# A change to a kernel

A Trainium2 kernel in raw Bass. Each change is traced through the code before it is run; then its result is given, and at the end why.

## The inputs

From the reference program:

~~~python
D_MODEL = 1024
BATCH = 1
SEQ = 512
DEPTH = 2
CHUNK = 64
Q_BLOCK = 128
HEAD_DIM = 64
N_HEADS_DIFF = 4
DIFF_V_DIM = 2 * HEAD_DIM
N_HEADS_SB = 8
N_HEADS_FOX = 8
W_DIFF = N_HEADS_DIFF * DIFF_V_DIM
W_SB = N_HEADS_SB * HEAD_DIM
W_FOX = N_HEADS_FOX * HEAD_DIM
D_MIX = W_DIFF + W_SB + W_FOX
ROT_DIM = HEAD_DIM // 4
ROPE_THETA = 500000.0
NORM_EPS = 1e-6
IN_SPLITS = [W_DIFF, W_DIFF, W_DIFF, W_DIFF,
             W_SB, W_SB, W_SB, W_SB,
             W_FOX, W_FOX, W_FOX, W_FOX,
             N_HEADS_FOX]
D_IN = sum(IN_SPLITS)
GRID_W = 64
CTX_LEN = 256
N_MIXERS = 4
EPS = 1e-6
NEG_INF = -1e30
F32 = jnp.float32
HY_ORDER = 2
HY_SHORT = 3
HY_EMB = 33
HY_FFN = 64
HY_FAST_DECAY = 0.3
HY_SLOW_DECAY = 1.5
HY_TARGET = 1e-2
HY_SHIFT = 0.05
SW_HQ = 16
SW_HKV = 4
SW_REP = SW_HQ // SW_HKV
SW_HD = 64
SW_WINDOW = 128
SW_BLOCK = SW_WINDOW
ROPE_BASE = 10000.0
GD_H = 8
GD_DK = 128
GD_DV = 128
GD_QK = GD_H * GD_DK
GD_V = GD_H * GD_DV
GD_CONV = 3
GD_CHUNK = 64
def setup_inputs(seed=0):
    out = dict(first_inputs(seed))
    for name, value in second_inputs(seed + 1).items():
        if name != "x":
            out[name + "_2"] = value
    return out
def setup_inputs(seed=0):
    import zlib
    import numpy as np
    out = dict(_drawn_inputs(seed))
    spreads = {}
    factors = {'diff_subln': 3.566,
     'ctx_2': 4.753,
     'ada_b_2': 3.944,
     'norm1_w_2': 8.0,
     'norm2_w_2': 39.707,
     'final_norm_w_2': 8.675,
     'hy_b_in_2': 7.938,
     'hy_short_b_2': 7.566,
     'hy_ffn_b1_2': 5.915,
     'hy_ffn_b2_2': 4.331,
     'hy_sin_freq_2': 8.0,
     'hy_b_out_2': 64.0,
     'sw_sink_2': 8.0}
    for name, (base, spread) in spreads.items():
        noise = np.random.default_rng([zlib.crc32(name.encode()), seed]).standard_normal(out[name].shape)
        drawn = base * np.exp(spread * noise) if base else spread * noise
        out[name] = jnp.asarray(drawn.astype(out[name].dtype))
    for name, factor in factors.items():
        out[name] = (out[name] * factor).astype(out[name].dtype)
    return out
~~~

## The kernel

This version passes the check below. Parts that the changes do not touch are left out, as marked.

~~~python
from contextlib import ExitStack
import math
import numpy as np
import concourse.bass as bass
from concourse import mybir
F32 = mybir.dt.float32
BF16 = mybir.dt.bfloat16
U32 = mybir.dt.uint32
ALU = mybir.AluOpType
ACT = mybir.ActivationFunctionType
AX_X = mybir.AxisListType.X
P = 128
D = 1024
KD = D // P
T = 512
TC = 256
DEPTH = 2
# ... lines 18 to 23 left out
TWO_PI = 2 * math.pi
WSLOTS = 6
# ... lines 26 to 36 left out
N_LV = _cols(LAYER_COLS, [("g_pre", KD), ("g_post", KD), ("subln", 1), ("lam_vec", 4), ("f_bias", 1),
                          ("lam_init", 1), ("one_minus", 1), ("ada_b", 48)])
N_GV = _cols(GLOBAL_COLS, [("norm1", 2 * KD), ("norm2", 2 * KD), ("final", KD),
# ... lines 40 to 53 left out
    two = lambda a: np.concatenate([a, a], axis=0)
# ... lines 55 to 62 left out
    for n, L in (("l", T), ("c", TC)):
        half = L // 2
# ... lines 65 to 78 left out
        tt = np.linspace(0.0, 1.0, L, dtype=np.float32)[:, None]
# ... lines 80 to 96 left out
    def take(self, n):
        a = self.at
        self.at += n
        return a
# ... lines 101 to 111 left out
        self.counts = {}
        self.last = None
        sems.phase = 0
    def mark(self, sem=None):
        sem = sem or f"{self.name}_step"
        self.counts[sem] = self.counts.get(sem, 0) + 1
        self.last = (self.sems[sem], self.counts[sem])
        return self.sems[sem]
def end_phase(A):
    if A.last:
        A.e.wait_ge(*A.last)
    if A.sems.phase:
        A.e.wait_ge(A.sems["cleared"], A.sems.phase)
    A.e.sem_inc(A.sems["arrived"], 1)
    A.sems.phase += 1
    A.e.wait_ge(A.sems["arrived"], 3 * A.sems.phase)
    A.counts = {}
    A.last = None
# ... lines 130 to 145 left out
def build(nc, a, out):
    with ExitStack() as ctx:
        S = Sems()
# ... lines 149 to 152 left out
        S["w_used"] = ctx.enter_context(nc.semaphore("w_used"))
# ... lines 154 to 168 left out
        ID_, ON_, GV_, LV_, LS_, MOD_ = (total.take(P), total.take(P), total.take(N_GV), total.take(N_LV),
# ... lines 170 to 172 left out
        AR_ = total.at
        AR_END = 57040
        M = ctx.enter_context(nc.sbuf_tensor("mem", [P, AR_END], F32))
        ps = ctx.enter_context(nc.psum_tensor("ps", [P, 8, 512], F32))
        def v(at, *dims, p=P, p0=0):
            n = int(np.prod(dims))
            x = M[p0:p0 + p, at:at + n]
            if len(dims) == 2:
                x = x.rearrange("p (a b) -> p a b", b=dims[1])
            if len(dims) == 3:
                x = x.rearrange("p (a b c) -> p a b c", b=dims[1], c=dims[2])
            return x
# ... lines 185 to 196 left out
        MISC = v(MISC_, 96)
# ... lines 198 to 200 left out
        def gv(name, i=0, n=1, p=P):
            at = GV_ + GLOBAL_COLS[name][0] + i
            return M[0:p, at:at + n]
# ... lines 204 to 212 left out
        mm = nc.tensor.matmul
        tr = nc.tensor.transpose
        act = nc.scalar.activation
        tt, ts, stt = nc.vector.tensor_tensor, nc.vector.tensor_scalar, nc.vector.scalar_tensor_tensor
# ... lines 217 to 235 left out
            def get(self, extra=0):
                s = self.get_half(extra)
                self.get_half(extra + 1)
                return s
            def next(self, halves=2):
                self.n += halves
            def done(self, pe, halves=2):
                self.e.wait_ge(*pe.last)
                self.e.sem_inc(S["w_used"], halves)
                self.n += halves
        N_HYB = 2 * (12 + 3)
        MOD_SLOTS = 24
        MOD_FIRST = 20
        H_PHASES = 3
# ... lines 250 to 252 left out
        BEFORE_FIRST = DEPTH * N_HYB + sum(HY_SLOTS)
        FIRST_RING = [(BEFORE_FIRST + i) % WSLOTS for i in range(WSLOTS)] + list(range(WSLOTS + 2, WSLOTS + 7)) + [LATE, WSLOTS + 1]
        FIRST_OPEN = PHASES_TO_SWA - 2
        PLACE = [n % 4 for n in range(DEPTH * N_HYB)] + [n % WSLOTS for n in range(DEPTH * N_HYB, BEFORE_FIRST)]
# ... lines 257 to 268 left out
        LANDED, FREED, seen = [], [], {}
# ... lines 270 to 313 left out
        def act_norm(A, src, sq, rs, n, bank, turn, loads=(), summed=False):
# ... lines 315 to 328 left out
        def pe_sums(bank, x, start, stop, at=0):
            groups = x.shape[-1] // P
            rows = P // groups
# ... lines 332 to 335 left out
        def pe_spread(A, rs, n, banks, at=0):
            rows = P // (n // P)
            for g, bank in enumerate(banks):
                m = mm(ps[:, bank, at:at + P], ONES[rows * g:rows * g + 1, :], rs[rows * g:rows * g + 1, 0:P],
                       start=True, stop=True)
            m.then_inc(A.mark("spread"), 1)
# ... lines 342 to 345 left out
        def pe_norm(A, sq, rs, n, bank, turn, banks=None):
            for k in range(KD):
                A.e.wait_ge(S["squares_v" if k % 2 else "squares"], (turn - 1) * 4 + k // 2 + 1)
                m = pe_sums(bank, sq[:, k, :], k == 0, k == KD - 1)
            m.then_inc(A.mark("stat"), 1)
            if banks:
                A.e.wait_ge(S["inverted"], turn)
                pe_spread(A, rs, n, banks)
# ... lines 354 to 366 left out
        RIGHT = [v(RIGHT_ + i * 1024, 4, 256) for i in range(4)]
        LEFT = [v(at, 4, P) for at in [HT_ + 4096 + i * 512 for i in range(4)] + [LEFT_, LEFT_ + 512]]
        WIDE_LEFT = [v(at, 4, 256) for at in (HT_ + 4096, HT_ + 5120, LEFT_)]
# ... lines 370 to 381 left out
        HK = [(kind, which, t) for kind in range(3) for which in "qkvg" for t in range(4)]
        SEVEN = [4 * c + t for c in (1, 3, 4, 5, 7, 8, 9, 11) for t in (0, 2)]
# ... lines 384 to 425 left out
        def quarter(s, t, i, j):
            return Wc[s][:, 4 * j:4 * j + 4, (t + i) * P:(t + i + 1) * P]
        def right(i, j):
            return HTL[:, 4 * i:4 * i + 4, 256 * j:256 * j + 256]
        def left(pair, i):
            return LEFT[(4 * pair + i) % 6]
        def pool_hyb_proj(A, l):
            gp = nc.gpsimd.tensor_tensor
# ... lines 434 to 444 left out
            for j in BLOCKS:
# ... lines 446 to 452 left out
                else:
                    pair = SEVEN.index(j)
                    x, places = [left(pair, i) for i in range(4)], [((4 * pair + i) % 6,) for i in range(4)]
                    w = lambda i, k: quarter(s, t, i, k)
                SUMS = ((w(1, 0), w(1, 1), ALU.add, 2), (x[0], w(0, 0), ALU.subtract, 1),
# ... lines 458 to 465 left out
        def pe_seven(A, l, j, s):
            first = 4 * BLOCKS.index(j)
            if j in SEVEN_V:
                SL = [WIDE_LEFT[i] for i in (1, 2, 0, 2)]
                w = lambda i, k: wide_quarter(s, i, k)
            else:
                SL = [left(SEVEN.index(j), i) for i in range(4)]
                w = lambda i, k: quarter(s, j % 4, i, k)
            PRODUCTS = ((w(0, 0), right(0, 0), 0), (SL[1], RIGHT[1], 2), (SL[0], RIGHT[0], 0), (SL[2], RIGHT[2], 3),
# ... lines 475 to 502 left out
        def act_seven_last(A, l, j):
            if HK[j][1] in "gq":
                fn, scale = {"g": (ACT.Silu, 1.0), "q": (ACT.Copy, 0.125)}[HK[j][1]]
# ... lines 506 to 508 left out
        def dve_seven(A, l, j):
            def add(out, unit, x, sem="product_read"):
                A.e.wait_ge(S["product"], PRODUCT_NO[unit])
                tt(out, seven(l, unit), x, ALU.add).then_inc(A.mark(sem), 1)
            for unit in products_of(j):
                _, i, u = unit
                C = corners(j, u)
# ... lines 516 to 761 left out
        HEADS = [(kind, pair) for kind in range(3) for pair in range(4)]
        UN = [(kind, pair, i) for kind, pair in HEADS for i in range(NQ)]
# ... lines 764 to 770 left out
        def pe_attn(A):
            for s in range(len(UN) + LAG):
                if s < len(UN):
                    kind, pair, i = UN[s]
# ... lines 775 to 788 left out
                if s >= LAG:
                    u = s - LAG
                    kind, pair, i = UN[u]
                    done = u - 1 if kind == 0 else u
# ... lines 793 to 805 left out
        def pe_pv(A, hh):
            kind, pair = HEADS[hh]
# ... lines 808 to 818 left out
        def act_attn(A):
            mxn = 0
            for s in range(len(UN) + LAG):
                if s >= LAG:
                    u = s - LAG
                    kind, pair, i = UN[u]
# ... lines 825 to 830 left out
                    src = ps[:, b:b + n, 0:(i + 1) * P].rearrange("p c (j q) -> p c j q", q=P)
                    act(dst, src, ACT.Copy).then_inc(A.mark("turned_out"), 1)
                if s < len(UN):
                    kind, pair, i = UN[s]
# ... lines 835 to 850 left out
        def dve_attn(A):
            def evac_o(hh):
                kind, pair = HEADS[hh]
# ... lines 854 to 862 left out
            for s in range(len(UN) + LAG + 1):
                if s < len(UN):
                    kind, pair, i = UN[s]
# ... lines 866 to 871 left out
                if 1 <= s <= len(UN):
                    u = s - 1
                    kind, pair, i = UN[u]
# ... lines 875 to 951 left out
        def pe_post_stat(A, k):
# ... lines 953 to 956 left out
            if k == KD - 1:
                m.then_inc(A.mark("stat"), 1)
# ... lines 959 to 962 left out
        def act_hyb_out(A, l):
            if l == DEPTH - 1:
                A.e.dma_start(CT, a["ctx"]).then_inc(S["const_in"], 16)
# ... lines 966 to 968 left out
            A.e.wait_ge(S["stat"], 1)
# ... lines 970 to 974 left out
            A.e.wait_ge(S["stat"], 2)
            act_root(A, RS[:, 0:P], ps[:, 0, 0:P], D)
            for k in range(KD):
                A.e.wait_ge(S["b_ready"], k + 1)
                act(SQ[:, k, :], XT[:, k, :], ACT.Square).then_inc(A.mark("squares"), 1)
                if l + 1 < DEPTH:
                    gain = LS_ + (l + 1) * N_LV + LAYER_COLS["g_pre"][0] + k
                    act(EARLY[:, k, :], XT[:, k, :], ACT.Copy, scale=M[:, gain:gain + 1]).then_inc(A.mark("f_ready"), 1)
            if l == DEPTH - 1:
                A.e.wait_ge(S["const_in"], 16)
            end_phase(A)
        def dve_hyb_out(A):
# ... lines 987 to 989 left out
            for h in range(4):
                q = blocks(QT[:, h, :])
                stt(q, q, SMALL[:, 8:9], spread(HEAD_BANKS, h * P), ALU.mult, ALU.mult).then_inc(A.mark(), 1)
                A.e.wait_ge(*A.last)
                tt(GT[:, h, :], GT[:, h, :], QT[:, h, :], ALU.mult).then_inc(A.mark("h_ready"), 1)
# ... lines 995 to 999 left out
            for k in range(KD):
                stt(blocks(YS[:, k, :]), blocks(YS[:, k, :]), lv("g_post", k), spread(POST_BANKS), ALU.mult, ALU.mult)\
                    .then_inc(A.mark(), 1)
                scaled = A.last
                if k:
                    tt(XT[:, k - 1, :], XT[:, k - 1, :], YS[:, k - 1, :], ALU.add).then_inc(A.mark("b_ready"), 1)
                A.e.wait_ge(*scaled)
            tt(XT[:, KD - 1, :], XT[:, KD - 1, :], YS[:, KD - 1, :], ALU.add).then_inc(A.mark("b_ready"), 1)
            end_phase(A)
        def side(n):
            return (T, XT, HTL) if n == 0 else (TC, CT, v(HT_ + KD * T, KD, TC))
        def act_mod_norm(A, n, sq, rs, layer, which, turn, bank=7, loads=(), summed=False):
            L, X, H = side(n)
            act_norm(A, X, sq, rs, L, bank, turn, loads, summed)
            for k in range(KD):
                A.e.wait_ge(S["scaled"], (turn - 1) * KD + k + 1)
                act(H[:, k, :], H[:, k, :], ACT.Identity, bias=mod(layer, which, k, n)).then_inc(A.mark("h_ready"), 1)
        def dve_mod_norm(A, n, sq, rs, layer, which, norm, turn, banks, summed=False):
            L, X, H = side(n)
            sc = v(MOD_ + layer * 96, 48, 2)[:, (which + 1) * KD:(which + 2) * KD, n]
            g = MISC[:, 40:48]
            if not summed:
                dve_squares(A, X, sq)
            stt(g, sc, 1.0, gv(norm, layer * KD, KD), ALU.add, ALU.mult).then_inc(A.mark(), 1)
            dve_invert(A, rs, turn)
            A.e.wait_ge(S["spread"], turn)
            for k in range(KD):
                stt(blocks(H[:, k, :]), blocks(X[:, k, :]), g[:, k:k + 1], spread(banks), ALU.mult, ALU.mult)\
                    .then_inc(A.mark("scaled"), 1)
            A.e.wait_ge(*A.last)
        ym = Map(AR_)
# ... lines 1031 to 1036 stand in the diff
        HEP, HEM, HOM, HOP = 2, 3, 1, 0
        FILTER_OF = (HEP, HEM, HOM, HOP)
        DATA_OF = (0, 1, 1, 0)
        class Hy:
            def __init__(s, n):
# ... lines 1042 to 1045 left out
                s.norm_banks = ((2, 3, 4, 5), (2, 3))[n]
                s.ne = L // P // 2
                s.U3_ = U3_ + 4096 * n
                s.U3 = v(s.U3_, 24, L)
                s.FWD = v(FWD_, 4, s.ne * s.H).rearrange("p a (t f) -> p a t f", f=s.H)
                s.INV = v(INV_, 4, s.ne * (s.H + 1)).rearrange("p a (f t) -> p a f t", t=s.H + 1)
                s.SIN_DC = v(INV_ + 2 * s.ne * (s.H + 1), s.H + 2)
                s.HE = v(HE_, 4, s.ne * 512).rearrange("p a (t n) -> p a t n", n=512)
                s.H2, s.HR = v(H2_, L + 1), v(HR_, L + 1)
                other = (HT_, HT_ + 2048)[n]
                s.KS = [v(KS_, 4 * s.ne, 512), v(other, 4 * s.ne, 512)]
# ... lines 1057 to 1063 stand in the diff
        CX_HE = [v(at, 4, 512) for at in (HE_, HE_ + 2048)]
        CX_FOLD = v(INV_ + 516, 8, TC // 2).rearrange("p (a b) t -> p a b t", a=2)
        OUT_TMP = [v(U3_ + 10240 + 512 * i, 512) for i in range(4)]
        W3_AT, FB_AT = (W3_, FWD_ + 512), (FB_, FWD_ + 1024)
        OUT_BIAS, OUT_BIAS_C = MISC[:, 48:56], MISC[:, 24:32]
        def window_slot(e, y, n, j):
            at = DEPTH * N_HYB + sum(HY_SLOTS[:y.n]) + 12 + n * y.ne + j
            e.wait_ge(S[f"w_in{PLACE[at]}"], LANDED[at])
            return v(SLOT_AT[PLACE[at]], 4, 512)
        def load_filter_out(e, sem, n, at=0):
            c, o = UNITS[n]
            for d in range(2):
                lo = o * 2048 + d * 1024 + c * 512
                e.dma_start(v(W3_AT[at], 512, p=64, p0=64 * d), a["hy_ffn_w3_2"][:, lo:lo + 512]).then_inc(sem, 16)
            e.dma_start(v(FB_AT[at], 512, p=1), a["hy_filter_bias_2"][o:o + 1, c * 512:(c + 1) * 512]).then_inc(sem, 16)
        def pe_filter(A, y, j, m, bank, at=0):
            r = 64 * (m % 2)
            lo = j * P
            h = (y.H2, y.H2, y.HR, y.HR)[m]
# ... lines 1083 to 1094 stand in the diff
            ra, rb, rc, rd = (y.HE[:, m, j, :] for m in range(4))
            x0, x1 = y.Q[:, 0, :], y.Q[:, 1, :]
            A.e.wait_ge(*A.last)
            if half == 0:
                tt(x0, ra, rb, ALU.add).then_inc(A.mark(), 1)
                tt(x1, ra, rb, ALU.subtract).then_inc(A.mark(), 1)
                A.e.wait_ge(*A.last)
                tt(ra, rc, rd, ALU.add).then_inc(A.mark(), 1)
                tt(rb, rc, rd, ALU.subtract).then_inc(A.mark(), 1)
            else:
                tt(rc, x0, ra, ALU.add).then_inc(A.mark(), 1)
                tt(rd, x0, ra, ALU.subtract).then_inc(A.mark(), 1)
# ... lines 1107 to 1119 stand in the diff
            for j in range(24):
                A.e.wait_ge(S["psum_full"], j + 1)
                if j >= 2:
                    A.e.wait_ge(S["dve_out"], j - 1)
                if j == 0:
                    A.e.wait_ge(S["d_ready"], 1)
                act(y.UT[j % 2][:, 1:L + 1], ps[:, j % 4, 0:L], ACT.Identity, bias=gv("hy_b_in", j)).then_inc(A.mark("act_out"), 1)
# ... lines 1127 to 1144 stand in the diff
                    s = st.get()
                if j >= 4:
                    A.e.wait_ge(S["act_out"], j - 3)
                for k in range(KD):
                    if j == 0:
                        A.e.wait_ge(S["h_ready"], k + 1)
                    m = mm(ps[:, j % 4, 0:L], Wc[s][:, k, (j % 4) * P:(j % 4 + 1) * P], H[:, k, :],
                           start=(k == 0), stop=(k == KD - 1))
                    if k == 0 and j % 4 == 0 and j:
                        m.then_inc(S["w_used"], 2)
                m.then_inc(A.mark("psum_full"), 1)
                if j == 0:
                    A.e.wait_ge(S["const_in"], 16 * 5)
                    mm(ps[0:64, 6, 0:L], v(FB_, 64, p=33), v(HR_, L, p=33), start=True, stop=True).then_inc(A.mark("e_ready"), 1)
                if j == 1:
                    A.e.wait_ge(S["c_ready"], 1)
                    mm(ps[:, 5, 0:L], v(FB_ + 64, P, p=64), v(H2_, L, p=64), start=True, stop=True).then_inc(A.mark("e_ready"), 1)
                for t in range(y.ne):
                    if j == FILTER_AT[t]:
                        if t == 0:
                            A.e.wait_ge(S["const_in"], 16 * 8)
                            A.e.wait_ge(S["i_ready"], 1)
                        for m in range(4):
                            if t:
                                A.e.wait_ge(S["filter_used"], m + 1)
                            pe_filter(A, y, t, m, 4 + m)
                if j == 23:
                    st.done(A)
                elif j % 4 == 3:
                    st.next()
            end_phase(A)
        FILTER_AT = (17, 19)
        MAGIC = 1.5 * 2.0 ** 23
# ... lines 1178 to 1211 stand in the diff
            for j in range(24):
                u, o = y.UT[j % 2], y.U3[:, j, :]
                A.e.wait_ge(S["act_out"], j + 1)
                ts(o, u[:, 1:L + 1], gv("hy_sw", 24 + j), gv("hy_sb", j), ALU.mult, ALU.add).then_inc(A.mark(), 1)
                A.e.wait_ge(*A.last)
                stt(o, u[:, 0:L], gv("hy_sw", j), o, ALU.mult, ALU.add).then_inc(A.mark(), 1)
                A.e.wait_ge(*A.last)
                stt(o, u[:, 2:L + 2], gv("hy_sw", 48 + j), o, ALU.mult, ALU.add).then_inc(A.mark("dve_out"), 1)
                for t in range(y.ne):
                    if j == FILTER_AT[t] + 1:
                        dve_filter(A, y, 0, t, 4 * t, 4)
                        dve_filter_fold(A, y, t, 0)
                        dve_filter_fold(A, y, t, 1)
            end_phase(A)
        LAST = len(UNITS) - 1
        def pe_hy_b(A, y, st):
            ne = y.ne
            def spectrum(n):
                A.e.wait_ge(S["filter_folded"], ne * n)
                A.e.sem_inc(S["w_used"], ne)
# ... lines 1232 to 1242 left out
            def filters(n):
                A.e.wait_ge(S["filter_in"], 48 * n)
                for j in range(ne):
                    for m in range(4):
                        if j:
                            A.e.wait_ge(S["filter_used"], 4 * (ne * (n - 1) + j - 1) + m + 1)
                        else:
                            A.e.wait_ge(S["act_out"], 4 * ne * n - 3 + m)
                        pe_filter(A, y, j, m, m)
            def turn(n):
                A.e.wait_ge(S["data_folded"], n + 1)
                for j in range(2 * ne):
                    A.e.wait_ge(S["filter_used" if n < LAST else "act_out"], 4 * ne * (n + 1) - 3 + j)
# ... lines 1256 to 1258 left out
            def data(n):
                c, o = UNITS[n]
                A.e.wait_ge(S["turned_out"], 2 * ne * (n + 1))
                for i in range(2 * ne):
                    if n and i < 2:
                        A.e.wait_ge(S["o_out"], 4 * n - 1 + i)
                    if i >= 2:
                        A.e.wait_ge(S["product_read"], 2 * ne * n + i - 1)
# ... lines 1267 to 1272 left out
                    m.then_inc(A.mark("c_ready"), 1)
            def inverse(n):
                KS = y.KS[n % 2]
                for b in range(4):
# ... lines 1277 to 1279 left out
                    if b == 0:
                        A.e.wait_ge(S["product_read"], 2 * ne * (n + 1) - 1)
                    if b >= 2:
                        A.e.wait_ge(S["o_out"], 4 * n + b - 1)
                    for i in range(2 * ne):
# ... lines 1285 to 1288 left out
                        sine, lo, hi = (y.SIN_DC, 0, y.H + 2) if i == 0 else (y.INV[:, 2 + kind, g, 1:], 1, y.H + 1)
# ... lines 1290 to 1303 left out
        def act_hy_b(A, y):
            ne = y.ne
            load_filter_out(A.e, S["filter_in"], 1)
            for n in range(-1, LAST + 1):
                if n < LAST:
# ... lines 1309 to 1311 left out
                    for i in range(4 * ne):
                        A.e.wait_ge(S["psum_full"], 4 * ne * (n + 1) + i + 1)
                        act(KS[:, i, :], ps[:, i % 4, :], ACT.Copy,
                            scale=gv("dft_" + y.tag, 0 if i in (0, 2 * ne) else 1)).then_inc(A.mark("act_out"), 1)
# ... lines 1316 to 1396 left out
        def pe_ctx_b(A, st):
            H = CX.H
# ... lines 1399 to 1416 left out
                A.e.sem_inc(S["w_used"], 1)
# ... lines 1418 to 1481 left out
        def act_ctx_b(A):
            H = CX.H
# ... lines 1484 to 1523 left out
        def dve_ctx_b(A):
            L, H = CX.L, CX.H
# ... lines 1526 to 1613 left out
        def pool_ctx_b(A):
            gp = nc.gpsimd.tensor_tensor
# ... lines 1616 to 1629 left out
        one = Map(AR_)
# ... lines 1631 to 1642 left out
        class Moe:
# ... lines 1644 to 1701 left out
            def plan(s):
# ... lines 1703 to 1708 left out
                for e in range(N_EXP):
                    pair = e // 2
# ... lines 1711 to 1747 left out
        def dve_top(A, m_, n, row, turn, done, after_rounds=None, after_count=None):
# ... lines 1749 to 1791 left out
        def pe_gate_stat(A, m_, z, ks, ready):
            L, _, H = side(z)
            rows = P // (L // P)
# ... lines 1795 to 1832 left out
        def pe_gate_rows(A, z, groups, done):
            H = side(z)[2]
# ... lines 1835 to 1865 left out
        def dve_gate_gain(A, m_):
            for z in m_.sides:
                scale = v(MOD_ + 96 * m_.layer, 48, 2)[:, 4 * KD:5 * KD, z]
# ... lines 1869 to 1883 left out
            nc.vector.tensor_copy(RINV[z], turned[:, :, 0]).then_inc(A.mark("e_ready"), 1)
# ... lines 1885 to 2207 left out
        def act_second_gate(A, m_):
            H = side(0)[2]
# ... lines 2210 to 2293 left out
        def act_aux(A, m_, spot):
            for n in m_.spots.get(spot, ()):
# ... lines 2296 to 2300 left out
                if kind == "x" and m_.ctx:
                    u, half = j // 2, j % 2
# ... lines 2303 to 2307 left out
                elif kind == "x":
                    for d in range(2):
                        ins = act(m_.XS[i % 2][:, 2 * j + d, :, 0:CAP_L],
                                  ps[:, bank, m_.wide * d:m_.wide * (d + 1)].rearrange("p (e s) -> p e s", s=CAP_L), ACT.Identity,
                                  bias=m_.shift(2 * j + d, 0))
                        ins.then_inc(A.mark("aux_act" if d else None), 1)
                elif kind == "xc":
                    for d in range(2):
                        ins = act(m_.XS[i % 2][:, 2 * j + d, :, CAP_L:],
                                  ps[:, bank, P * d:P * d + P].rearrange("p (e s) -> p e s", s=CAP_C), ACT.Identity,
                                  bias=m_.shift(2 * j + d, 1))
# ... lines 2319 to 2321 left out
        def dve_aux(A, m_, spot):
            for n in m_.spots.get(spot, ()):
# ... lines 2324 to 2332 left out
                elif kind == "i":
                    copy = nc.vector.tensor_copy
                    for u in range(2):
                        for r in range(2):
                            e, at = 4 * i + 2 * u + r, 18 * u
                            rows = ps[64 * r:64 * r + 64, bank, :]
# ... lines 2339 to 2463 left out
                    A.e.sem_inc(S["w_used"], 2)
# ... lines 2465 to 2529 left out
        def dve_moe_d(A, m_):
# ... lines 2531 to 2535 left out
            def product(e):
# ... lines 2537 to 2547 left out
            def scale(group):
# ... lines 2549 to 2621 left out
        def act_sw_a(A):
            e = A.e
            loads = ((v(AX_, 1024), a["k_axial"]), (v(OS_, 512), a["k_masks"]))
# ... lines 2625 to 2651 left out
        def pe_sw_a(A, st):
            pe_norm(A, SQW(T), v(RT2_, T), T, 7, 1, SW_BANKS[0])
            for j, (w, n, t) in enumerate(SWT):
                L, _, H = side(n)
# ... lines 2656 to 2703 left out
        def act_sw_rope(A, r):
            src = r if r < 8 else 8 + (r - 8) // 2
# ... lines 2706 to 2807 left out
        def act_sw_c(A):
            for s in range(len(SU) + SLAG):
# ... lines 2810 to 2822 left out
                if s < len(SU):
# ... lines 2824 to 2831 left out
                    for c in range(2):
                        act(PW[s % 4][:, c, 0:wd], score_cols(s, c, 0, wd), ACT.Exp,
                            bias=MISC[:, 32 + at + c:33 + at + c], accum_out=MISC[:, 40 + at + c:41 + at + c]).then_inc(A.mark(), 1)
                    act(MISC[:, 48 + at:50 + at], MISC[:, 48 + at:50 + at], ACT.Exp).then_inc(A.mark("probs"), 1)
            end_phase(A)
        def dve_sw_c(A):
            def evac_o(w):
                A.e.wait_ge(S["o_full"], w + 1)
                for h in range(2):
                    g, i, _ = SU[4 * w + 2 * h]
                    src = turn_bank(("out", w, 0))[64 * h:64 * h + 64].rearrange("p (a b q) -> p a b q", a=2, b=2)
# ... lines 2843 to 2877 left out
        def pe_final(A):
# ... lines 2879 to 2882 left out
            A.e.wait_ge(S["inverted"], 1)
            pe_spread(A, FINAL_RS, T, GATE_SPREAD, P)
        def act_final(A, m_):
# ... lines 2886 to 2889 left out
            A.e.wait_ge(S["stat"], 1)
# ... lines 2891 to 2900 left out
        def dve_final(A):
            dve_invert(A, FINAL_RS, 1)
            A.e.wait_ge(S["spread"], 1)
            for k in range(KD):
                stt(blocks(HTL[:, k, :]), blocks(XT[:, k, :]), gv("final", k), spread(GATE_SPREAD, P), ALU.mult, ALU.mult)\
                    .then_inc(A.mark("scaled"), 1)
            A.e.wait_ge(*A.last)
        MOES = [Moe(0), Moe(1)]
        @block.sync
        def _(sp):
# ... lines 2911 to 2916 left out
            for l in range(DEPTH):
                wi, wo = (a[n][bass.ds(l, 1)] for n in ("w_in", "w_out"))
                def project(c):
                    for half in range(2):
                        st.load(wi[:, 2 * c + half].rearrange("o p n -> (o p) n"))
# ... lines 2922 to 2927 left out
                for c in range(1, 12):
                    project(c)
                    for slot in range(DEPTH * MOD_SLOTS):
# ... lines 2931 to 2934 left out
            for y in HYENAS:
# ... lines 2936 to 2951 left out
        def _(e):
            A = Engine(e, "pe", S)
            st = Stream(e)
            pe_setup(A)
            for l in range(DEPTH):
# ... lines 2957 to 2965 stand in the diff
            pe_sw_a(A, st)
            pe_sw_c(A)
            pe_second_gate(A, MOES[1], st)
            pe_moe_d(A, MOES[1], st)
            pe_final(A)
        @block.scalar
        def _(e):
            A = Engine(e, "act", S)
            act_setup(A)
            for l in range(DEPTH):
# ... lines 2976 to 2984 stand in the diff
            act_sw_a(A)
            act_sw_c(A)
            act_second_gate(A, MOES[1])
            act_moe_d(A, MOES[1])
            act_final(A, MOES[1])
        @block.vector
        def _(e):
            A = Engine(e, "dve", S)
            dve_setup(A)
            for l in range(DEPTH):
# ... lines 2995 to 3003 stand in the diff
            dve_sw_a(A)
            dve_sw_c(A)
            dve_second_gate(A, MOES[1])
            dve_moe_d(A, MOES[1])
            dve_final(A)
        @block.gpsimd
        def _(e):
            A = Engine(e, "pool", S)
# ... lines 3012 to 3017 stand in the diff
                    pool_first_gate(A)
                if p == PHASES_TO_SWA - 1:
                    pool_experts(A, MOES[0])
                clear_last_phase(A)
def pack_vectors(inp):
# ... lines 3023 to 3030 left out
    for l in range(DEPTH):
# ... lines 3032 to 3042 left out
    g = {
        "norm1": np.concatenate([col(inp["norm1_w_2"][l]) for l in range(2)], axis=1),
        "norm2": np.concatenate([col(inp["norm2_w_2"][l]) for l in range(2)], axis=1),
        "final": col(inp["final_norm_w_2"]), "hy_b_in": col(inp["hy_b_in_2"]),
        "hy_sw": np.concatenate([col(inp["hy_short_w_2"][i]) for i in range(3)], axis=1),
        "hy_sb": col(inp["hy_short_b_2"]), "hy_b_out": col(inp["hy_b_out_2"]),
        "ffn_b1": short(f(inp["hy_ffn_b1_2"])[:, None]), "ffn_b2": short(np.tile(f(inp["hy_ffn_b2_2"]), 2)[:, None]),
        "freq": short(np.tile(f(inp["hy_sin_freq_2"]).T, (2, 1))), "sink": np.broadcast_to(f(inp["sw_sink_2"])[None], (P, 16)),
# ... lines 3051 to 3055 left out
WEIGHTS = ["hy_ffn_w1_2", "hy_ffn_w2_2", "hy_ffn_w3_2", "hy_filter_bias_2"]
# ... lines 3057 to 3067 left out
def expert_slots(gate, up, down, halves_first):
# ... lines 3069 to 3071 left out
    pairs = ((g, u, 0, 0), (g, u, 1, 1), (d, d, 0, 1)) if halves_first else ((g, g, 0, 1), (u, u, 0, 1), (d, d, 0, 1))
    for at, (x, y, cx, cy) in enumerate(pairs):
        for half in range(2):
            to = 4 * half + 2 * at if halves_first and at < 2 else 4 * at + 2 * half
            out[:, to], out[:, to + 1] = x[cx, half], y[cy, half]
# ... lines 3077 to 3079 left out
def prepare(inputs):
# ... lines 3081 to 3083 left out
    w_in = f("w_in")
# ... lines 3085 to 3096 left out
    arrays["hy_ffn_w2_2"] = np.tile(f("hy_ffn_w2_2"), (1, 2))
# ... lines 3098 to 3114 left out
~~~

## The check

Each version is built for the chip and then run in the instruction-level simulator with its race detector on. The run must end, and the outputs must be finite and agree with the reference within bounds. A version can fail by a data race, a semaphore race, a deadlock, NaN or inf, wrong values, a read of memory that it has not written, or a refusal by the build. The simulator fills memory that was never written with NaN and refuses most reads of bytes that still belong to an earlier tile.

## Change 1, to the kernel above

~~~diff
--- before.py
+++ after.py
@@ -1031,6 +1031,7 @@
         U3_, FWD_, INV_ = ym.take(24 * 512), ym.take(4 * 2 * 256), ym.take(4 * 2 * 257)
         KS_, HE_, H2_, HR_ = ym.take(4096), ym.take(4096), ym.take(513), ym.take(513)
         W3_, FB_ = ym.take(512), ym.take(512)
+        YR_, YL_, YB_ = ym.take(3 * 1024), ym.take(3 * 512), ym.take(48)
         assert ym.at <= AR_END, ym.at
         FB = v(FB_, 512, p=1)
         UNITS = [(0, 0), (1, 0), (0, 1), (1, 1)]
@@ -1057,7 +1058,7 @@
                 s.Q_ = (HT_ + KD * T, HT_)[n]
                 s.Q = v(s.Q_, 4, 512)
                 s.FOLD = v(s.Q_, 8, s.H).rearrange("p (a b) t -> p a b t", a=2)
-                s.UT = [v(KS_ + i * 516, L + 2) for i in range(2)]
+                s.UT = [v(KS_ + i * 516, L + 2) for i in range(2 if n else 4)]
             def natural(s, c):
                 return v(s.U3_ + 4 * c * s.L, 2 * s.ne, 512)
         HYENAS = [Hy(0), Hy(1)]
@@ -1083,12 +1084,12 @@
             lo += (0, 1, 1, 0)[m]
             mm(ps[:, bank, :], h[r:r + 64, lo:lo + P], v(W3_AT[at], 512, p=64, p0=r), start=True, stop=True)\
                 .then_inc(A.mark("filter_full"), 1)
-        def dve_filter(A, y, n, j, done, bank, biased=None):
+        def dve_filter(A, y, n, j, done, bank, biased=None, ms=range(4)):
             w = window_slot(A.e, y, n, j)
-            for m in range(4):
+            for m in ms:
                 A.e.wait_ge(S["filter_full"], done + m + 1)
                 tt(y.HE[:, m, j, :], ps[:, bank + m, :], w[:, m, :], ALU.mult).then_inc(A.mark("filter_used"), 1)
-            if j == 0:
+            if j == 0 and 0 in ms:
                 A.e.wait_ge(*A.last)
                 tt(y.HE[0:1, 0, 0, :], y.HE[0:1, 0, 0, :], FB, ALU.add).then_inc(A.mark(biased), 1)
         def dve_filter_fold(A, y, j, half):
@@ -1107,13 +1108,14 @@
                 A.e.wait_ge(*A.last)
                 tt(ra, x1, rb, ALU.add).then_inc(A.mark(), 1)
                 tt(rb, x1, rb, ALU.subtract).then_inc(A.mark("filter_folded"), 1)
-        def act_hy_a(A, y):
+        def hy_loads(y):
+            return [(v(FWD_, 4 * y.ne * y.H), a[f"k_fwd_{y.tag}"]), (v(INV_, 4 * y.ne * (y.H + 1)), a[f"k_inv_{y.tag}"]),
+                     (v(HR_, y.L, p=33), a[f"k_pos_{y.tag}"]), (v(FB_, 64, p=33), a["hy_ffn_w1_2"]),
+                     (v(FB_ + 64, P, p=64), a["hy_ffn_w2_2"])]
+        def act_hy_ctx(A, y):
             e = A.e
             L = y.L
-            pairs = [(v(FWD_, 4 * y.ne * y.H), a[f"k_fwd_{y.tag}"]), (v(INV_, 4 * y.ne * (y.H + 1)), a[f"k_inv_{y.tag}"]),
-                     (v(HR_, L, p=33), a[f"k_pos_{y.tag}"]), (v(FB_, 64, p=33), a["hy_ffn_w1_2"]),
-                     (v(FB_ + 64, P, p=64), a["hy_ffn_w2_2"])]
-            act_mod_norm(A, y.n, v(KS_, KD, L), v(y.Q_, L), 0, 0, 1, loads=pairs, summed=not y.n)
+            act_mod_norm(A, y.n, v(KS_, KD, L), v(y.Q_, L), 0, 0, 1, loads=hy_loads(y))
             for r in range(2):
                 A.e.wait_ge(S["b_ready"], r + 1)
                 act(v(H2_, L, p=(64, P)[r]), v(y.Q_, L, p=(64, P)[r]), ACT.Sin).then_inc(A.mark("c_ready"), 1)
@@ -1127,18 +1129,13 @@
                 if j == 3:
                     A.e.wait_ge(S["e_ready"], 2)
                     load_filter_out(e, S["const_in"], 0)
-                    if y.n:
-                        e.wait_ge(S["const_in"], 16 * 8)
-                        load_filter_out(e, S["const_in"], 1, 1)
-            A.e.wait_ge(S["const_in"], 16 * (11 if y.n else 8))
-            end_phase(A)
-        def pe_hy_a(A, y, st):
+                    e.wait_ge(S["const_in"], 16 * 8)
+                    load_filter_out(e, S["const_in"], 1, 1)
+            A.e.wait_ge(S["const_in"], 16 * 11)
+            end_phase(A)
+        def pe_hy_ctx(A, y, st):
             L = y.L
-            if y.n:
-                pe_norm(A, v(KS_, KD, L), v(y.Q_, L), L, 7, 1, y.norm_banks)
-            else:
-                A.e.wait_ge(S["inverted"], 1)
-                pe_spread(A, v(y.Q_, L), L, y.norm_banks)
+            pe_norm(A, v(KS_, KD, L), v(y.Q_, L), L, 7, 1, y.norm_banks)
             _, _, H = side(y.n)
             for j in range(24):
                 if j % 4 == 0:
@@ -1178,34 +1175,209 @@
         PI2_HI = 6.28125
         PI2_LO = TWO_PI - PI2_HI
         PI_IN = 3.1415925
-        def dve_hy_a(A, y):
+        def dve_angle(A, y, r, bank):
             L = y.L
-            dve_mod_norm(A, y.n, v(KS_, KD, L), v(y.Q_, L), 0, 0, "norm1", 1, y.norm_banks, summed=not y.n)
-            if y.n:
-                for z, out_bias in enumerate((OUT_BIAS, OUT_BIAS_C)):
-                    tt(out_bias, gv("hy_b_out", 0, KD), v(MOD_, 48, 2)[:, 2 * KD:3 * KD, z], ALU.mult).then_inc(A.mark(), 1)
+            A.e.wait_ge(S["e_ready"], r + 1)
+            rows = (64, P)[r]
+            x, n = v(y.Q_, L, p=rows), v(y.Q_ + 512, L, p=rows)
+            src = ps[0:rows, bank, 0:L]
+            ts(x, src, gv("ffn_b1" if r == 0 else "ffn_b2", p=rows), gv("freq", r, p=rows), ALU.add, ALU.mult).then_inc(A.mark(), 1)
+            A.e.wait_ge(*A.last)
+            ts(n, x, 1 / TWO_PI, MAGIC, ALU.mult, ALU.add).then_inc(A.mark(), 1)
+            A.e.wait_ge(*A.last)
+            ts(n, n, -MAGIC, None, ALU.add).then_inc(A.mark(), 1)
+            A.e.wait_ge(*A.last)
+            stt(x, n, -PI2_HI, x, ALU.mult, ALU.add).then_inc(A.mark(), 1)
+            A.e.wait_ge(*A.last)
+            stt(x, n, -PI2_LO, x, ALU.mult, ALU.add).then_inc(A.mark(), 1)
+            A.e.wait_ge(*A.last)
+            ts(x, x, PI_IN, -PI_IN, ALU.min, ALU.max).then_inc(A.mark("b_ready"), 1)
+        def hy_tile(j):
+            return HYENAS[0].UT[j % 4]
+        def hy_left(b, i):
+            return v((KS_ + 2064, KS_ + 2576, KS_ + 3088, YL_, YL_ + 512, YL_ + 1024)[(4 * b + i) % 6], 4, P)
+        HY_RIGHT = [v(YR_, 4, 256), v(YR_ + 1024, 4, 256), right(0, 1), v(YR_ + 2048, 4, 256)]
+        HY_BLOCKS, HY_BANKS = 12, 6
+        FILTER_PAIR = {(8, 6): (0, 0), (9, 4): (0, 1), (10, 1): (1, 0), (10, 4): (1, 1)}
+        NO_BIAS, TAP_BIAS = v(YB_, 24), v(YB_ + 24, 24)
+        def hy_product(b, i):
+            return ps[:, (7 * b + i) % HY_BANKS, 0:256]
+        def hy_corner(b, i, k):
+            return hy_tile(2 * b + i)[:, 1 + 256 * k:257 + 256 * k]
+        def pool_hy_lat(A):
+            gp = nc.gpsimd.tensor_tensor
+            A.last, A.counts = None, {}
+            for b in range(HY_BLOCKS):
+                n = DEPTH * N_HYB + b // 2 * 2
+                for half in range(2):
+                    A.e.wait_ge(S[f"w_in{PLACE[n + half]}"], LANDED[n + half])
+                w = lambda i, k: quarter(PLACE[n], 2 * b % 4, i, k)
+                x = [hy_left(b, i) for i in range(4)]
+                SUMS = ((w(1, 0), w(1, 1), ALU.add), (x[0], w(0, 0), ALU.subtract),
+                        (w(0, 0), w(1, 0), ALU.subtract), (w(0, 1), x[1], ALU.subtract))
+                for i, (one, two, op) in enumerate(SUMS):
+                    if 4 * b + i >= 6:
+                        b_, i_ = divmod(4 * b + i - 6, 4)
+                        A.e.wait_ge(S["product"], 7 * b_ + (2, 1, 3, 5)[i_] + 1)
+                    if A.last:
+                        A.e.wait_ge(*A.last)
+                    gp(x[i], one, two, op).then_inc(A.mark("weights"), 1)
+        def pe_hy_lat(A, st):
+            y = HYENAS[0]
+            A.e.wait_ge(S["inverted"], 1)
+            pe_spread(A, v(y.Q_, T), T, y.norm_banks)
+            for b in range(HY_BLOCKS):
+                if b % 2 == 0:
+                    s = st.get()
+                w = lambda i, k: quarter(s, 2 * b % 4, i, k)
+                SL, R = [hy_left(b, i) for i in range(4)], HY_RIGHT
+                PRODUCTS = ((w(0, 0), right(0, 0), 0, 0), (SL[1], R[1], 2, 2), (SL[0], R[0], 0, 0), (SL[2], R[2], 3, 3),
+                            (w(0, 1), right(1, 0), 0, 0), (SL[3], right(1, 1), 4, 0), (w(1, 1), R[3], 0, 4))
+                for i, (one, two, lefts, rights) in enumerate(PRODUCTS):
+                    if 7 * b + i >= HY_BANKS:
+                        b_, i_ = divmod(7 * b + i - HY_BANKS, 7)
+                        A.e.wait_ge(*((S["product_read"], 6 * b_ + i_) if i_ else (S["copied"], b_ + 1)))
+                    if lefts:
+                        A.e.wait_ge(S["weights"], 4 * b + lefts)
+                    if rights and b == 0:
+                        A.e.wait_ge(S["data_folded"], rights)
+                    for k in range(4):
+                        if b == 0 and i == 0:
+                            A.e.wait_ge(S["h_ready"], k + 1)
+                        m = mm(hy_product(b, i), one[:, k, :], two[:, k, :], start=(k == 0), stop=(k == 3))
+                        if b and b % 2 == 0 and i == 0 and k == 0:
+                            m.then_inc(S["w_used"], 2)
+                    m.then_inc(A.mark("product"), 1)
+                    if (b, i) == (0, 3):
+                        A.e.wait_ge(S["const_in"], 16 * 5)
+                        mm(ps[0:64, 6, 0:T], v(FB_, 64, p=33), v(HR_, T, p=33), start=True, stop=True).then_inc(A.mark("e_ready"), 1)
+                    if (b, i) == (1, 2):
+                        A.e.wait_ge(S["c_ready"], 1)
+                        mm(ps[:, 7, 0:T], v(FB_ + 64, P, p=64), v(H2_, T, p=64), start=True, stop=True).then_inc(A.mark("e_ready"), 1)
+                    if (b, i) in FILTER_PAIR:
+                        t, pair = FILTER_PAIR[b, i]
+                        if (t, pair) == (0, 0):
+                            A.e.wait_ge(S["const_in"], 16 * 8)
+                            A.e.wait_ge(S["i_ready"], 1)
+                        for r in range(2):
+                            if t or pair:
+                                A.e.wait_ge(S["filter_used"], 4 * t + 2 * pair + r - 1)
+                            pe_filter(A, y, t, 2 * pair + r, 6 + r)
+                if b == HY_BLOCKS - 1:
+                    st.done(A)
+                elif b % 2:
+                    st.next()
+            end_phase(A)
+        def act_hy_lat(A):
+            y = HYENAS[0]
+            def sine(r):
+                A.e.wait_ge(S["b_ready"], r + 1)
+                act(v(H2_, T, p=(64, P)[r]), v(y.Q_, T, p=(64, P)[r]), ACT.Sin).then_inc(A.mark("c_ready"), 1)
+            def first_product(b):
+                A.e.wait_ge(S["product"], 7 * b + 1)
+                if b >= 2:
+                    A.e.wait_ge(S["dve_out"], 2 * (b - 1))
+                act(hy_corner(b, 0, 0), hy_product(b, 0), ACT.Copy).then_inc(A.mark("copied"), 1)
+            def middle_tap(b):
+                A.e.wait_ge(S["j_ready"], b + 1)
+                for j in (2 * b, 2 * b + 1):
+                    act(y.U3[:, j, :], hy_tile(j)[:, 1:T + 1], ACT.Identity, bias=TAP_BIAS[:, j:j + 1], scale=gv("hy_sw", 24 + j))\
+                        .then_inc(A.mark("k_ready"), 1)
+            act_mod_norm(A, 0, v(KS_, KD, T), v(y.Q_, T), 0, 0, 1, loads=hy_loads(y), summed=True)
+            first_product(0)
+            sine(0)
+            first_product(1)
+            sine(1)
+            A.e.wait_ge(S["e_ready"], 2)
+            load_filter_out(A.e, S["const_in"], 0)
+            middle_tap(0)
+            for b in range(2, HY_BLOCKS):
+                first_product(b)
+                middle_tap(b - 1)
+            middle_tap(HY_BLOCKS - 1)
+            A.e.wait_ge(S["const_in"], 16 * 8)
+            end_phase(A)
+        def dve_hy_lat(A):
+            y = HYENAS[0]
+            def right_sums():
+                r00, r01, r10, r11 = right(0, 0), right(0, 1), right(1, 0), right(1, 1)
+                R = HY_RIGHT
+                A.e.wait_ge(S["h_ready"], KD)
+                for out, one, two in ((R[0], r01, r00), (R[1], r11, R[0]), (R[2], r11, r01), (R[3], r10, R[1])):
+                    tt(out, one, two, ALU.subtract).then_inc(A.mark("data_folded"), 1)
+                    A.e.wait_ge(*A.last)
+            def biases():
+                taps = [gv("hy_sw", 24 * i, 24) for i in range(3)]
+                ts(NO_BIAS, gv("hy_b_in", 0, 24), -1.0, None, ALU.mult).then_inc(A.mark(), 1)
+                tt(TAP_BIAS, taps[0], taps[1], ALU.add).then_inc(A.mark(), 1)
+                A.e.wait_ge(*A.last)
+                tt(TAP_BIAS, TAP_BIAS, taps[2], ALU.add).then_inc(A.mark(), 1)
+                A.e.wait_ge(*A.last)
+                tt(TAP_BIAS, TAP_BIAS, gv("hy_b_in", 0, 24), ALU.mult).then_inc(A.mark(), 1)
+                A.e.wait_ge(*A.last)
+                tt(TAP_BIAS, TAP_BIAS, gv("hy_sb", 0, 24), ALU.add).then_inc(A.mark(), 1)
+                A.e.wait_ge(*A.last)
+            def outer_taps(b):
+                for j in (2 * b, 2 * b + 1):
+                    u, o = hy_tile(j), y.U3[:, j, :]
+                    A.e.wait_ge(S["k_ready"], j + 1)
+                    stt(o, u[:, 0:T], gv("hy_sw", j), o, ALU.mult, ALU.add).then_inc(A.mark(), 1)
+                    A.e.wait_ge(*A.last)
+                    stt(o, u[:, 2:T + 2], gv("hy_sw", 48 + j), o, ALU.mult, ALU.add).then_inc(A.mark("dve_out"), 1)
+            def joined(b):
+                C = lambda i, k: hy_corner(b, i, k)
+                def add(i, out, x, sem="product_read"):
+                    A.e.wait_ge(S["product"], 7 * b + i + 1)
+                    tt(out, hy_product(b, i), x, ALU.add).then_inc(A.mark(sem), 1)
+                for j in (2 * b, 2 * b + 1):
+                    nc.vector.tensor_copy(hy_tile(j)[:, 0:T + 2:T + 1], NO_BIAS[:, j:j + 1].to_broadcast([P, 2])).then_inc(A.mark(), 1)
+                A.e.wait_ge(S["copied"], b + 1)
+                add(1, C(1, 0), C(0, 0))
+                A.e.wait_ge(*A.last)
+                add(2, C(0, 1), C(1, 0))
+                A.e.wait_ge(*A.last)
+                add(3, C(1, 1), C(0, 1), None)
+                add(3, C(1, 0), C(1, 0))
+                if b:
+                    outer_taps(b - 1)
+                if b in (9, 10):
+                    dve_filter(A, y, 0, b - 9, 4 * (b - 9), 6, ms=(0, 1))
+                add(4, C(0, 0), C(0, 0))
+                add(5, C(0, 1), C(0, 1))
+                A.e.wait_ge(*A.last)
+                add(6, C(1, 0), C(1, 0))
+                A.e.wait_ge(*A.last)
+                A.e.sem_inc(S["j_ready"], 1)
+            dve_mod_norm(A, 0, v(KS_, KD, T), v(y.Q_, T), 0, 0, "norm1", 1, y.norm_banks, summed=True)
+            biases()
+            right_sums()
+            dve_angle(A, y, 0, 6)
+            joined(0)
+            dve_angle(A, y, 1, 7)
+            A.e.wait_ge(S["c_ready"], 2)
+            nc.vector.memset(y.H2[:, T:T + 1], 0.0).then_inc(A.mark(), 1)
+            A.e.wait_ge(*A.last)
+            nc.vector.tensor_copy(y.HR, y.H2[:, ::-1]).then_inc(A.mark("i_ready"), 1)
+            for b in range(1, HY_BLOCKS):
+                joined(b)
+                if b in (9, 10):
+                    dve_filter(A, y, 0, b - 9, 4 * (b - 9), 4, ms=(2, 3))
+                    dve_filter_fold(A, y, b - 9, 0)
+                    dve_filter_fold(A, y, b - 9, 1)
+            outer_taps(HY_BLOCKS - 1)
+            end_phase(A)
+        def dve_hy_ctx(A, y):
+            L = y.L
+            dve_mod_norm(A, y.n, v(KS_, KD, L), v(y.Q_, L), 0, 0, "norm1", 1, y.norm_banks)
+            for z, out_bias in enumerate((OUT_BIAS, OUT_BIAS_C)):
+                tt(out_bias, gv("hy_b_out", 0, KD), v(MOD_, 48, 2)[:, 2 * KD:3 * KD, z], ALU.mult).then_inc(A.mark(), 1)
             for r in range(2):
-                A.e.wait_ge(S["e_ready"], r + 1)
-                rows = (64, P)[r]
-                x, n = v(y.Q_, L, p=rows), v(y.Q_ + 512, L, p=rows)
-                src = ps[0:rows, 6 - r, 0:L]
-                ts(x, src, gv("ffn_b1" if r == 0 else "ffn_b2", p=rows), gv("freq", r, p=rows), ALU.add, ALU.mult).then_inc(A.mark(), 1)
-                A.e.wait_ge(*A.last)
-                ts(n, x, 1 / TWO_PI, MAGIC, ALU.mult, ALU.add).then_inc(A.mark(), 1)
-                A.e.wait_ge(*A.last)
-                ts(n, n, -MAGIC, None, ALU.add).then_inc(A.mark(), 1)
-                A.e.wait_ge(*A.last)
-                stt(x, n, -PI2_HI, x, ALU.mult, ALU.add).then_inc(A.mark(), 1)
-                A.e.wait_ge(*A.last)
-                stt(x, n, -PI2_LO, x, ALU.mult, ALU.add).then_inc(A.mark(), 1)
-                A.e.wait_ge(*A.last)
-                ts(x, x, PI_IN, -PI_IN, ALU.min, ALU.max).then_inc(A.mark("b_ready"), 1)
+                dve_angle(A, y, r, 6 - r)
                 A.e.wait_ge(S["c_ready"], r + 1)
             nc.vector.memset(y.H2[:, L:L + 1], 0.0).then_inc(A.mark(), 1)
             A.e.wait_ge(*A.last)
             nc.vector.tensor_copy(y.HR, y.H2[:, ::-1]).then_inc(A.mark("i_ready"), 1)
-            if y.n:
-                A.e.wait_ge(S["stat"], 1)
+            A.e.wait_ge(S["stat"], 1)
             for u in y.UT:
                 nc.vector.memset(u[:, 0:1], 0.0).then_inc(A.mark(), 1)
                 nc.vector.memset(u[:, L + 1:L + 2], 0.0).then_inc(A.mark("d_ready" if u is y.UT[1] else None), 1)
@@ -2957,9 +3129,9 @@
                 pe_hyb_proj(A, st, l)
                 pe_attn(A)
                 pe_hyb_out(A, st, l)
-            pe_hy_a(A, HYENAS[0], st)
+            pe_hy_lat(A, st)
             pe_hy_b(A, HYENAS[0], st)
-            pe_hy_a(A, HYENAS[1], st)
+            pe_hy_ctx(A, HYENAS[1], st)
             pe_ctx_b(A, st)
             pe_first_gate(A, MOES[0], st)
             pe_moe_both(A, MOES[0], st)
@@ -2976,9 +3148,9 @@
                 act_hyb_proj(A, l)
                 act_attn(A)
                 act_hyb_out(A, l)
-            act_hy_a(A, HYENAS[0])
+            act_hy_lat(A)
             act_hy_b(A, HYENAS[0])
-            act_hy_a(A, HYENAS[1])
+            act_hy_ctx(A, HYENAS[1])
             act_ctx_b(A)
             act_first_gate(A, MOES[0])
             act_moe_d(A, MOES[0])
@@ -2995,9 +3167,9 @@
                 dve_hyb_proj(A, l)
                 dve_attn(A)
                 dve_hyb_out(A)
-            dve_hy_a(A, HYENAS[0])
+            dve_hy_lat(A)
             dve_hy_b(A, HYENAS[0])
-            dve_hy_a(A, HYENAS[1])
+            dve_hy_ctx(A, HYENAS[1])
             dve_ctx_b(A)
             dve_first_gate(A, MOES[0])
             dve_moe_d(A, MOES[0])
@@ -3012,6 +3184,8 @@
             for p in range(PHASES_TO_SWA + 3):
                 if p in (1, 1 + H_PHASES):
                     pool_hyb_proj(A, p // H_PHASES)
+                if p == 1 + DEPTH * H_PHASES:
+                    pool_hy_lat(A)
                 if p == PHASES_TO_SWA - 3:
                     pool_ctx_b(A)
                 if p == PHASES_TO_SWA - 2:
~~~

### Trace

1. Hunks in order.
- New regions `YR_` (3072), `YL_` (1536), `YB_` (48) floats: 18624 bytes per partition more.
- `s.UT` has four tiles for the latent side.
- `dve_filter` gains `ms`; its bank stays `bank + m`.
- `hy_loads` is split out; the `*_hy_a` functions become context-only `*_hy_ctx`.
- New `dve_angle`, `pool_hy_lat`, `pe_hy_lat`, `act_hy_lat`, `dve_hy_lat`: seven products per block in banks 0-5, filters in 6-7, semaphores `product`, `product_read`, `copied`, `weights`, `data_folded`, `j_ready`, `k_ready`, `dve_out`.
- Call sites, and Pool at `p == 1 + DEPTH * H_PHASES`.

2. Space. The earlier `ym` sum is 12288+2048+2056+4096+4096+513+513+512+512 = 26634; with 4656 more it is 31290. `AR_` is left out, so the total cannot be formed. Inside `KS_`: tiles at 0, 516, 1032, 1548 end at 2062; lefts at 2064, 2576, 3088 end at 3600, below 4096. No overlap.

3. Algebra. With S1=a10+a11, S2=S1−a00, S3=a00−a10, S4=a01−S2, T1=r01−r00, T2=r11−T1, T3=r11−r01, R[3]=r10−T2:
- C00=P0+P4=a00·r00+a01·r10.
- C01=P0+S2T2+S1T1+S4·r11, the Winograd form.
- C11=P0+S2T2+S1T1+S3T3, taken before `add(5)`.
- C10 must exclude S1T1: it is P0+P1+P3+P6, and P6=a11(r10−T2) carries the right sign.
The padding −b with `TAP_BIAS` = (w0+w1+w2)·b+sb reproduces zero padding of the biased input.

4. T3 is written in place over `right(0, 1)` after R[0] has read it, each step followed by `wait_ge(*A.last)`. PE reads r01 only as R[2] after `data_folded>=3`. Product 4 reads `right(1, 0)`, k=4..7; product 1 earlier waited `data_folded>=2`, which follows `h_ready>=8`. Ordered.

5. Banks. Product g=7b+i reuses the bank of g−6. Per block `product_read` counts add1=1, add2=2, the second add3=3, add4..6=4..6, so `6*b_+i_` matches. For b=0,i=6: `copied>=1`. For b=1,i=2 (g=9, prior i_=3): `product_read>=3`, marked on the second add3; the first add3 precedes it on the same engine, both reads. For b=11,i=6: g=83, prior 77=(11,0), `copied>=12`, which ACT gives. Norm banks 2-5: product 0 waits `h_ready`; product 1 waits through `h_ready>=8`, after all `scaled`. Closed.

6. Within `joined`: `add(3, C(1,1), C(0,1), None)` reads C01; `add(5, C(0,1), C(0,1))` overwrites it. For b=0 `outer_taps` is skipped, and between them stand `add(3, C10)` and `add(4)` with no `A.last` wait. Is this write-after-read ordered? `add(5)` waits `product>=6` only; product 5 needs `weights>=4` and no read of block 0. So no semaphore chain joins them. It is one engine with two instructions between; the Trainium skill, "VectorE: DVE Perf Modes", warns of same-engine read-after-write and says one intervening op removes it, and does not say a write-after-read is hazardous. For b≥1 the waits inside `outer_taps` are on its own marks, which follow the read of C01 in queue order and so cover it. The same shape exists in `add(2)`: it reads C10, then a wait, so that one is closed. `add(6)` reads C10 after a wait on add5. A possible risk at b=0 only.

7. Tiles. `first_product(b)` writes tile 2b%4 after `dve_out >= 2(b−1)`, i.e. outer taps of block b−2, which followed `k_ready` of `middle_tap(b−2)`. The DVE padding writes in `joined(b)` follow `outer_taps(b−2)` in `joined(b−1)` with `A.last` waits after. At b=0, ACT writes `KS_`, the old `sq` area; with `summed=True` no squares go there as far as printed.

8. Progress. ACT order: fp(0), sine(0), fp(1), sine(1), mt(0), fp(2). DVE: angle0, joined(0), angle1, `c_ready>=2`, joined(1). angle0 needs `e_ready` 1, after product (0,3); products 0-3 need no reads. sine(0) follows. PE (1,0) needs `product_read` 1 from joined(0). (1,2) needs 3, then `c_ready>=1`, giving `e_ready` 2. fp(1) needs product 8, available. joined(1): `outer_taps(0)` needs mt(0), which needs `j_ready` 1. fp(2) needs `dve_out>=2` and product 15; (2,0) needs `6+1`=7. All met. In general PE (b+1,2) needs add3 of b; fp(b) precedes mt(b−1) and needs only (b,0), which needs add1 of b−1. No cycle.

9. Filters. PE banks 6+r. DVE: ms (0,1) with base 6 gives 6,7; ms (2,3) with base 4 gives 6,7. (9,4) waits `filter_used` 1,2, from inside joined(9) after add3, needing products ≤(9,3) and `k_ready` of block 8. Fine. (10,1) waits 3,4, given after joined(9), which needs products to (9,6). (10,4) waits 5,6 from joined(10). Bank 6/7 first use waits `i_ready`, after both angles. The bias add now follows `wait(A.last)` on m=1. It needs `FB` loaded: `filter_full` follows `const_in>=128`. Folds use `Q`, free after sine(1). `load_filter_out` overwrites `FB_` after `e_ready>=2`. `const_in` wait 80: five loads, the next three issued only after `e_ready`.

10. Pool. It reads slot n = N_HYB·2 + b//2·2 after `w_in`; one slot `PLACE[n]` as PE's `get` returns the first half's slot; that mapping is left out. Slot release: `w_used` fires on the first matmul of block b even, after block b−1's product 5 waited `weights>=4(b−1)+4`, so Pool's reads are done. Left reuse: index 4b+i−6, last PE reader by (2,1,3,5): SL[0] product 2, SL[1] 1, SL[2] 3, SL[3] 5. Correct. Pool's own reads: x[0] is read by sum 1, x[1] by sum 3, chained by `A.last`. b=1,i=2 waits product 3; i=3 waits 2; b=2,i=0 waits 4, i=1 waits 6. Satisfiable.

11. Pool phase. Hybrid phases: `pool_hyb_proj` runs at p=1 and 4 for l=0,1 (`p // 3` = 0, 1), so phase 0 is setup and p=7 is the first Hyena phase. It matches. Pool writes `KS_+2064..3600` at the start of the phase, waiting only for weights. Was that region in use? `act_mod_norm` passes `v(KS_, KD, T)` as `sq`, with `summed=True`; `dve_squares` is skipped, and `act_norm` is left out. The preceding phase wrote `SQ` squares, consumed in a place left out. Pool's entry follows `clear_last_phase`, also left out; the passing `pool_hyb_proj` resets are not printed, while this one resets `counts`, so `weights` starts at 1 per phase provided it was cleared.

12. `j_ready`, `k_ready`, `copied`, `weights` must exist in the semaphore list, which is left out; names like `i_ready`, `h_ready` suggest a lettered series. `j_ready` is raised by a sequencer `sem_inc` after a wait on add6's completion, which follows add4, add5 and the padding copy through earlier waits. `TAP_BIAS` is complete before `j_ready`. GpSimd touches SBUF only; each `tt` has at most one PSUM input.

13. Weighing. No certain fault appears. The riskiest accesses are the bank 6/7 reuse, closed by `filter_used >= 4t+2pair+r−1`, and the in-place T3, closed by the `data_folded` waits. Open are the same-engine write-after-read on C01 at b=0, the unseen space total and rounding from the Winograd sums in fp32. The forecast is a pass, a data race next.

Verdict before the run: it passes the check (chance of passing: 66 in 100).

### Result

The version passed the check. It also gave the right result on a Trainium2 chip.

## Why change 1 passed

A near version failed with a data race:

~~~text
PsumBankConflict: PSUM bank conflict (core 0): PE WRITE(ps) and the earlier Activation READ(ps) both use PSUM bank 0, partitions 0-31, and nothing orders them: the earlier instruction is Activation instruction #505 and engine PE is only synchronized with Activation instructions through #504.
Prior Instruction I-13124 : ACT Activation wait:S[product_b]>=1 out=[dt.float32@mem_set+41985:[[57040, 128], [1, 256]]] in=[dt.float32@ps_set:[[4096, 128], [1, 256]], 0, 1, 0] func=ActivationFunctionType.Copy  update:S[copied_b]++1
[cut]
~~~

From that version to this one (the hunks that bear on the fault; 6 others are left out):

~~~diff
--- before.py
+++ after.py
@@ -1199,9 +1198,9 @@
             return v((KS_ + 2064, KS_ + 2576, KS_ + 3088, YL_, YL_ + 512, YL_ + 1024)[(4 * b + i) % 6], 4, P)
         HY_RIGHT = [v(YR_, 4, 256), v(YR_ + 1024, 4, 256), right(0, 1), v(YR_ + 2048, 4, 256)]
-        HY_BLOCKS = 12
+        HY_BLOCKS, HY_BANKS = 12, 6
+        FILTER_PAIR = {(8, 6): (0, 0), (9, 4): (0, 1), (10, 1): (1, 0), (10, 4): (1, 1)}
         NO_BIAS, TAP_BIAS = v(YB_, 24), v(YB_ + 24, 24)
         def hy_product(b, i):
-            n = 7 * b + i
-            return ps[:, n % 4, 256 * (n // 4 % 2):256 * (n // 4 % 2) + 256]
+            return ps[:, (7 * b + i) % HY_BANKS, 0:256]
         def hy_corner(b, i, k):
             return hy_tile(2 * b + i)[:, 1 + 256 * k:257 + 256 * k]
@@ -1236,6 +1235,6 @@
                             (w(0, 1), right(1, 0), 0, 0), (SL[3], right(1, 1), 4, 0), (w(1, 1), R[3], 0, 4))
                 for i, (one, two, lefts, rights) in enumerate(PRODUCTS):
-                    if 7 * b + i >= 8:
-                        b_, i_ = divmod(7 * b + i - 8, 7)
+                    if 7 * b + i >= HY_BANKS:
+                        b_, i_ = divmod(7 * b + i - HY_BANKS, 7)
                         A.e.wait_ge(*((S["product_read"], 6 * b_ + i_) if i_ else (S["copied"], b_ + 1)))
                     if lefts:
@@ -1255,14 +1254,14 @@
                     if (b, i) == (1, 2):
                         A.e.wait_ge(S["c_ready"], 1)
-                        mm(ps[:, 5, 0:T], v(FB_ + 64, P, p=64), v(H2_, T, p=64), start=True, stop=True).then_inc(A.mark("e_ready"), 1)
-                for t in range(y.ne):
-                    if b == FILTER_BLOCK[t]:
-                        if t == 0:
+                        mm(ps[:, 7, 0:T], v(FB_ + 64, P, p=64), v(H2_, T, p=64), start=True, stop=True).then_inc(A.mark("e_ready"), 1)
+                    if (b, i) in FILTER_PAIR:
+                        t, pair = FILTER_PAIR[b, i]
+                        if (t, pair) == (0, 0):
                             A.e.wait_ge(S["const_in"], 16 * 8)
                             A.e.wait_ge(S["i_ready"], 1)
-                        for m_ in range(4):
-                            if t:
-                                A.e.wait_ge(S["filter_used"], m_ + 1)
-                            pe_filter(A, y, t, m_, 4 + m_)
+                        for r in range(2):
+                            if t or pair:
+                                A.e.wait_ge(S["filter_used"], 4 * t + 2 * pair + r - 1)
+                            pe_filter(A, y, t, 2 * pair + r, 6 + r)
                 if b == HY_BLOCKS - 1:
                     st.done(A)
~~~

The tightest place is PSUM reuse in `pe_hy_lat`. The rule comes from the Trainium skill, "PSUM — Partial Sum Buffer": two engines on one bank and quadrant collide even on different columns, so the guard goes by bank, and the message applies that rule.

The near version packed two 256-column products per bank, `ps[:, n % 4, 256 * (n // 4 % 2):...]`, and waited only for product n−8, the last user of the same columns. Products 0 and 4 both sit in bank 0, and product 4 had no wait because `7 * b + i >= 8` is false. The prior instruction, waiting `S[product_b]>=1` and raising `S[copied_b]`, is `first_product(0)` reading product 0. The message is cut before naming the PE write, but the printed lines leave only product 4: the next product in bank 0, product 8, waits for `copied >= 1`.

Here `ps[:, (7 * b + i) % HY_BANKS, 0:256]` gives each product a whole bank, and `divmod(7 * b + i - HY_BANKS, 7)` names that bank's previous user. Bank 0 is next written by product 6, after `copied >= 1`. For DVE readers, `6 * b_ + i_` matches the six marks per block. The price is banks 4 and 5, so the filter matmuls go to `6 + r`, held by `filter_used`.

The trace in hindsight. Step 5 decided it: one product per bank, with `copied>=1` before product 6. The counts in step 8 hold: "(2,0) needs `6+1`=7" is right, since g=14 reuses 8=(1,1). Step 8 is false where it says fp(b) "needs only (b,0)": for b >= 2 `first_product` also waits for `dve_out >= 2 * (b - 1)`. That count comes from `outer_taps(b - 2)`, after `middle_tap(b - 2)`, which is earlier on ACT, so there is still no cycle. Steps 2, 10, 11 and 12 rested on left-out lines (`AR_`, `get_half`, `clear_last_phase`, the semaphore list). The pass settles the space total, the Pool phase, the b=0 write-after-read on C01 for the race detector, and the rounding; the chip run also gave the right result.

To carry over. When matmul outputs narrower than a bank rotate through PSUM while ScalarE or VectorE read earlier ones, map each output to its bank and quadrants and check that every matmul waits for the last reader of that bank in those quadrants, not of the same columns.
